# A change to a kernel

A Trainium2 kernel in raw Bass. Each change is traced through the code before it is run; then its result is given, and at the end why.

## The inputs

From the reference program:

~~~python
D_MODEL = 1024
BATCH = 1
SEQ = 512
DEPTH = 4
CHUNK = 64
QBLOCK = 128
ROPE_THETA = 10000.0
NORM_EPS = 1e-6
N_MIXERS = 3
A_HEADS = 8
A_QK_DIM = 64
A_V_DIM = 2 * A_QK_DIM
A_WIDTH = A_HEADS * A_V_DIM
A_QK_WIDTH = A_HEADS * 2 * A_QK_DIM
A_IN = 2 * A_QK_WIDTH + A_WIDTH + A_WIDTH
B_WIDTH = D_MODEL
B_CONV = 31
B_IN = 3 * B_WIDTH
C_HEADS = 8
C_NOPE = 128
C_ROPE = 64
C_QK = C_NOPE + C_ROPE
C_V = 128
C_Q_LORA = 256
C_KV_LORA = 128
C_WIDTH = C_HEADS * C_V
C_IN = C_Q_LORA + C_KV_LORA + C_ROPE + C_WIDTH
N_A = (DEPTH + 2) // 3
N_B = (DEPTH + 1) // 3
N_C = DEPTH // 3
DEPTH_2 = 1
EPS = 1e-6
POOL_WINDOWS = (2, 4, 8, 16)
POOL_WIDTH = D_MODEL
POOL_GROUP = POOL_WIDTH // len(POOL_WINDOWS)
LRU_WIDTH = D_MODEL
LRU_BLOCKS = 16
LRU_BLOCK = LRU_WIDTH // LRU_BLOCKS
CONV_WIDTH = 4
LRU_C = 8.0
SB_HEADS = 8
SB_HEAD_DIM = 128
SB_WIDTH = SB_HEADS * SB_HEAD_DIM
Q_BLOCK = 128
N_BRANCH = 3
IN_COLS = POOL_WIDTH + LRU_WIDTH + 3 * SB_WIDTH + N_BRANCH * D_MODEL
def setup_inputs(seed=0):
    out = dict(first_inputs(seed))
    for name, value in second_inputs(seed + 1).items():
        if name != "x":
            out[name + "_2"] = value
    return out
def setup_inputs(seed=0):
    import zlib
    import numpy as np
    out = dict(_drawn_inputs(seed))
    spreads = {}
    factors = {'a_norm_g': 4.236,
     'a_q_norm_g': 8.0,
     'a_k_norm_g': 8.0,
     'a_sub_norm_g': 8.0,
     'b_norm_g': 8.0,
     'b_b_in': 8.0,
     'b_conv_b': 8.0,
     'b_ln_g': 8.0,
     'b_ln_b': 8.0,
     'c_norm_g': 8.0,
     'c_cq_norm_g': 8.0,
     'c_ckv_norm_g': 8.0,
     'c_q_norm_g': 8.0,
     'c_k_norm_g': 8.0,
     'norm_mix_2': 20.537,
     'b_gate_2': 64.0,
     'b_rg_2': 200.0,
     'b_ig_2': 200.0,
     'q_norm_2': 61.849,
     'k_norm_2': 64.0,
     'norm_ffn_2': 20.483,
     'pool_scale_2': 6.674,
     'conv_b_2': 64.0}
    for name, (base, spread) in spreads.items():
        noise = np.random.default_rng([zlib.crc32(name.encode()), seed]).standard_normal(out[name].shape)
        drawn = base * np.exp(spread * noise) if base else spread * noise
        out[name] = __import__('jax').numpy.asarray(drawn.astype(out[name].dtype))
    for name, factor in factors.items():
        out[name] = (out[name] * factor).astype(out[name].dtype)
    return out
~~~

## The kernel

This version passes the check below. Parts that the changes do not touch are left out, as marked.

~~~python
import math
from contextlib import ExitStack
import numpy as np
import concourse.bass as bass
from concourse import mybir
F32 = mybir.dt.float32
F32R = mybir.dt.float32r
BF16 = mybir.dt.bfloat16
ACT = mybir.ActivationFunctionType
ALU = mybir.AluOpType
AX_X = mybir.AxisListType.X
P = 128
SEQ = 512
DM = 1024
DC = DM // P
QT = SEQ // P
HEADS = 8
TPB = 16
EPS = 1e-6
DFF = 2816
FC = DFF // P
CONV = 31
PE_TAPS = 7
LCONV = 4
WINDOWS = (2, 4, 8, 16)
MASKED = -2.0 ** 127
BLOCKS_HEADS = 2 * HEADS
BLOCKS_OUT = DC * DC // TPB
BLOCKS_CONV = 3 * DC * DC // TPB
BLOCKS_LATENT = 2 + 2 * (HEADS // 2)
BLOCKS_BRANCH = DC
BLOCKS_LRU = 3 * DC // 2
BLOCKS_UP = FC
BLOCKS_DOWN = 12
N_BLOCKS = (2 * (BLOCKS_HEADS + BLOCKS_OUT) + BLOCKS_CONV + BLOCKS_OUT + BLOCKS_LATENT + BLOCKS_OUT
            + BLOCKS_HEADS + BLOCKS_BRANCH + BLOCKS_LRU + BLOCKS_BRANCH + BLOCKS_OUT + BLOCKS_UP + BLOCKS_DOWN)
VECS = [
# ... lines 38 to 44 left out
VEC_AT = {}
for _n, _c in VECS:
    VEC_AT[_n] = (sum(c for _, c in VECS[:[n for n, _ in VECS].index(_n)]), _c)
N_VEC = sum(c for _, c in VECS)
TABLES = [("cos", SEQ), ("sin", SEQ), ("ident", P), ("mean128", P), ("mean64", P), ("turn", P),
          ("mask_chunk", P), ("mask_causal", P), ("inv_count", 4 * 16)]
TABLE_AT = {}
for _n, _c in TABLES:
    TABLE_AT[_n] = (sum(c for _, c in TABLES[:[n for n, _ in TABLES].index(_n)]), _c)
N_TABLE = sum(c for _, c in TABLES)
def build(nc: bass.Bass, w_stream, x_in, vec_in, table_in, w_pool_in, w_lru_in, out):
    with ExitStack() as ctx:
        sems = {}
        def S(name):
            if name not in sems:
                sems[name] = ctx.enter_context(nc.semaphore(name.replace(".", "_")))
            return sems[name]
        top = [(nc.sbuf_base + 31) // 32 * 32]
        def at(name, shape, dt=F32, offset=None):
            size = int(np.prod(shape[1:])) * (2 if dt == BF16 else 4)
            size = (size + 31) // 32 * 32
            if offset is None:
                offset = top[0]
                top[0] += size
            return nc.alloc_sbuf_tensor_at(name, list(shape), dt, offset=offset)
# ... lines 70 to 91 left out
        def V(name, c=0, n=1):
            a = VEC_AT[name][0] + c
            return vec[:, a:a + n] if isinstance(a, int) else vec[:, bass.ds(a, n)]
        def T(name):
            a, n = TABLE_AT[name]
            return tab[:, a:a + n]
# ... lines 98 to 100 left out
            def __init__(self, prefix, start=work):
                self.prefix, self.at = prefix, start
            def __call__(self, name, shape, dt=F32):
                size = int(np.prod(shape[1:])) * 4
                t = at(f"{self.prefix}_{name}", shape, dt, self.at)
                self.at += (size + 31) // 32 * 32
                assert self.at <= work_end, (self.prefix, name, self.at - work_end)
                return t
        def attention_area(kind, ai=0):
            A = Area(f"{kind}{ai}")
            b = {"y_hi": A("y_hi", [P, DC, SEQ], F32R), "y_lo": A("y_lo", [P, DC, SEQ], F32R)}
            if kind == "S":
                b["pool"] = A("pool", [P, DC, SEQ])
            names = ["qn", "kn", "sq_q", "sq_k", "q", "k", "v_t", "v", "out"]
            if kind == "A":
                names += ["rot1", "rot2", "gate", "sq_o"]
            if kind == "C":
                names += ["gate", "qrn", "q_rope", "k_rope"]
                b["sq_r"], b["rot2"], b["rot1"] = sq_x[0], sq_x[1], sq_sum
                b["cq_hi"], b["cq_lo"] = A("cq_hi", [P, 2, SEQ], F32R), A("cq_lo", [P, 2, SEQ], F32R)
                b["ckv_hi"], b["ckv_lo"] = A("ckv_hi", [P, SEQ], F32R), A("ckv_lo", [P, SEQ], F32R)
            factors = ["q", "k"] + (["q_rope", "k_rope"] if kind == "C" else [])
            for s in names:
                if s in factors:
                    b[s + "_lo"] = at(f"{kind}{ai}_{s}_lo", [P, SEQ], F32R, A.at)
                    b[s] = A(s, [P, SEQ])
                    b[s + "_hi"] = A(s + "_hi", [P, SEQ], F32R)
                else:
                    b[s] = A(s, [P, SEQ])
            b["root_q"], b["root_k"], b["root_o"], b["root_r"] = b["q"], b["k"], b["out"], b.get("rot2")
            n_p = {"A": 4, "C": 2, "S": 5}[kind]
            b["p"] = [A(f"p{i}", [P, SEQ - P if kind == "C" and i == 0 else SEQ]) for i in range(n_p)]
            b["w"] = A("w", [P, 1280])
            b["wt"] = A("wt", [P, 1280])
            b["neg_max"] = A("neg_max", [P, 8])
            b["sums"] = A("sums", [P, 8])
            b["rsum"] = A("rsum", [P, 8])
            b["gq"], b["gk"] = A("gq", [P, 2]), A("gk", [P, 2])
            if kind == "C":
                b["turn_q"], b["turn_k"] = V("a0_lq", 0, P), V("a0_lk", 0, P)
            if kind == "A":
                b["turn_q"], b["turn_k"] = A("turn_q", [P, P])[:], A("turn_k", [P, P])[:]
                b["sub_g"] = A("sub_g", [P, 1])
                b["lam"] = A("lam", [P, 8])
                b["lprod"] = A("lprod", [P, P])
# ... lines 146 to 150 left out
        B = {"y_hi": b_area("y_hi", [P, DC, SEQ], F32R), "y_lo": b_area("y_lo", [P, DC, SEQ], F32R),
# ... lines 152 to 161 left out
        M = {"lru_hi": s_area("lru_hi", [P, DC, SEQ], F32R), "lru_lo": s_area("lru_lo", [P, DC, SEQ], F32R),
# ... lines 163 to 170 left out
        F = {"hi": f_area("hi", [P, FC, SEQ], F32R), "lo": f_area("lo", [P, FC, SEQ], F32R),
             "up": f_area("up", [P, SEQ])}
        PB = ctx.enter_context(nc.psum_tensor("proj", [P, 4, SEQ], F32))
        AX = ctx.enter_context(nc.psum_tensor("aux", [P, 4, SEQ], F32))
# ... lines 175 to 189 left out
        N_OF = [(t + 1) * P for t in range(QT)]
        W_AT = [0, 128, 384, 768]
        WT_AT = [0, 512, 896, 1152]
        WT_COPY = [(0, 512), (512, 384), (896, 384)]
        class Steps:
            def __init__(self, eng, sem):
                self.eng, self.sem, self.base, self.n = eng, sem, 0, 0
            def __call__(self, ins):
                self.n += 1
                ins.then_inc(self.sem, 1)
                self.eng.wait_ge(self.sem, self.base + self.n)
            def behind(self, ins):
                self.n += 1
                ins.then_inc(self.sem, 1)
                self.eng.wait_ge(self.sem, self.base + self.n - 1)
            def all(self):
                self.eng.wait_ge(self.sem, self.base + self.n)
            def enter(self, i, per):
                self.saved, self.per = self.base + self.n, per
                self.base, self.n = self.saved + i * per, 0
            def leave(self, turns):
                assert self.n == self.per, (self.n, self.per)
                self.base, self.n = self.saved + turns * self.per, 0
# ... lines 213 to 215 left out
            def load(n, slot):
                sp.dma_start(w_raw[slot][:], w_stream[bass.ds(n, 1)].rearrange("a p f -> p (a f)"))\
                    .then_inc(S(f"raw_landed{slot}"), 16)
# ... lines 219 to 235 left out
            def split(slot, n, first):
                pool.wait_ge(S(f"raw_landed{slot}"), 16 * n + 16)
                for half in range(2):
                    tiles = slice(half * TPB // 2, (half + 1) * TPB // 2)
                    raw = w_raw[slot][:, tiles.start * P:tiles.stop * P]
                    hi, lo = (w[slot][:, tiles, :].rearrange("p t c -> p (t c)") for w in (w_hi, w_lo))
                    if not first:
                        pool.wait_ge(S(f"w_used{slot}"), 2 * n - 1 + half)
                        pool.sem_inc(S("halves_begun"), 1)
                    pool.tensor_scalar(hi, raw, 1.0, 0.0, ALU.mult, ALU.add).then_inc(S(f"w_rounded{slot}"), 1)
                    pool.wait_ge(S(f"w_rounded{slot}"), 2 * n + 1 + half)
                    pool.tensor_tensor(lo, raw, hi.bitcast(F32), ALU.subtract).then_inc(S(f"w_split{slot}"), 1)
# ... lines 248 to 255 left out
        def _(pe):
            def bank(b, n_used):
                if not (isinstance(n_used, int) and n_used == 0):
                    pe.wait_ge(S(f"bank_drained{b}"), n_used)
            def block_split(slot, n, half=1):
                pe.wait_ge(S(f"w_split{slot}"), 2 * n + 1 + half)
# ... lines 262 to 276 left out
            def h_ready(r):
                return lambda kc: pe.wait_ge(S("h_lo"), DC * r + kc + 1)
            def statistics(r):
                if r == 0:
                    pe.wait_ge(S("tab_landed"), 16)
                    pe.wait_ge(S("consts"), 3)
                pe.wait_ge(S("x_sum"), DC * (r + 1))
                pe.matmul(AX[:, 3, :], mean128, sq_sum[:], start=True, stop=True).then_inc(S("x_summed"), 1)
# ... lines 285 to 294 left out
                def product(out_ap, q, k, part, start):
                    for i_, (l, r_) in enumerate((("_hi", "_hi"), ("_lo", "_hi"), ("_hi", "_lo"))):
                        pe.matmul(out_ap, b[q + l][part, rows], b[k + r_][part, 0:N], start=(start and i_ == 0), stop=False)
# ... lines 298 to 311 left out
            def mix(kind, b, n, cur):
                pe.wait_ge(S("wt_copied"), 3 * n)
                if cur:
                    pe.wait_ge(S("k_ready"), n + 1)
                for kb in range(QT):
                    N = (QT - kb) * P
                    mm = pe.matmul(AX[:, 3, kb * P:SEQ], b["v"][:, kb * P:(kb + 1) * P],
                                   b["wt"][:, WT_AT[kb]:WT_AT[kb] + N], start=(kb == 0), stop=(kb == QT - 1))
                mm.then_inc(S("mixed"), 1)
            def out_sum(b, na):
                pe.wait_ge(S("o_squared"), na)
                pe.matmul(AX[:, 1, :], mean128, b["sq_o"][:], start=True, stop=True).then_inc(S("o_summed"), 1)
            def head(kind, b, n, na, wn, un, cur, prev, e=0, pair=None, r=None):
                first_h = h_ready(r) if r is not None else None
                if cur:
# ... lines 327 to 358 left out
                if cur:
# ... lines 360 to 369 left out
                    sums_of = mean64 if kind == "A" else mean128
                    pe.matmul(AX[:, 0, :], sums_of, b["sq_q"][:], start=True, stop=True).then_inc(S("q_summed"), 1)
                    if kind == "A":
                        pe.matmul(AX[:, 1, :], b["turn_q"], b["qn"][:], start=True, stop=True).then_inc(S("q_turned"), 1)
                    if kind == "C" and e == 0:
                        pe.wait_ge(S("qr_squared"), pair + 1)
                        pe.matmul(AX[:, 1, :], mean64, b["sq_r"][:], start=True, stop=True).then_inc(S("qr_summed"), 1)
                        pe.matmul(AX[:, 2, :], b["turn_q"], b["qrn"][:], start=True, stop=True).then_inc(S("qr_turned"), 1)
                    if kind == "C":
                        bank(2, un[2])
# ... lines 380 to 388 left out
                    if kind == "A":
                        pe.matmul(AX[:, 2, :], mean64, b["sq_k"][:], start=True, stop=True).then_inc(S("k_summed"), 1)
                        pe.matmul(AX[:, 3, :], b["turn_k"], b["kn"][:], start=True, stop=True).then_inc(S("k_turned"), 1)
                    else:
                        pe.matmul(AX[:, 3, :], mean128, b["sq_k"][:], start=True, stop=True).then_inc(S("k_summed"), 1)
                if cur:
                    bank(3, un[3])
# ... lines 396 to 398 left out
                    def last_tile(kcs):
                        mm = tile(PB[:, 3, :], 1, j0, *h, kcs, k1=7, frees=(0 if kind == "C" and e == 1 and kcs[0] == 0 else None))
                        if kcs[-1] == 7:
                            mm.then_inc(S("bank_ready3"), 1)
                    if not prev:
                        last_tile(K8)
                    else:
                        last_tile(K8[:5])
                        if late:
                            pe.wait_ge(S("qr_ready"), pair + 1)
                        turn_weights(kind, b, n, cur, (0, 1))
                        last_tile(K8[5:6])
# ... lines 411 to 414 left out
                    else:
                        pe.wait_ge(S("q_ready"), n + 1)
                    for j in range(QT):
                        mm = pe.transpose(AX[:, 0, j * P:(j + 1) * P], b["v_t"][:, j * P:(j + 1) * P], ident)
# ... lines 419 to 427 left out
            def turn_weights(kind, b, n, cur, groups):
                pe.wait_ge(S("weights"), 4 * n)
                frees = {"A": ["q_ready", "q_ready", "k_ready"], "C": ["q_ready", None, None], "S": ["q_ready", None, None]}[kind]
                for j in groups:
                    kbs = ((0,), (1,), (2, 3))[j]
                    if cur and frees[j]:
                        pe.wait_ge(S(frees[j]), n + 1)
                    for kb in kbs:
                        for t in range(kb, QT):
                            a = WT_AT[kb] - WT_COPY[j][0] + (t - kb) * P
                            mm = pe.transpose(AX[:, j, a:a + P], b["w"][:, W_AT[t] + kb * P:W_AT[t] + (kb + 1) * P], ident)
                    mm.then_inc(S("turned"), 1)
            def project_out(w0, u, y, y_wait, last_head=None, given=2):
                early = K8[:7] if last_head else []
# ... lines 442 to 472 left out
                    def pair_body(p, r_, first):
                        for e in range(2):
                            un = [u0[0] + 2 * p + e, u0[1] + 3 * p + (2 if e else 0), u0[2] + 2 * p + e, u0[3] + 2 * p + e]
                            head(kind, b, n0 + 2 * p + e, 0, w0 + p, un, True, not (first and e == 0), e, p, r_ if e == 0 else None)
# ... lines 477 to 498 left out
            def y_of(b, n_last):
                hi_lo = (lambda kc: b["y_hi"][:, kc, :], lambda kc: b["y_lo"][:, kc, :])
                return hi_lo, lambda kc: pe.wait_ge(S("y_lo"), n_last - HEADS + kc + 1)
            def attention_layer(kind, phase, b, r):
                last = heads(kind, phase, b, r)
                y, y_wait = y_of(b, HEAD0[phase] + HEADS)
                project_out(*plan[phase + "o"], y, y_wait, last, given=1)
# ... lines 506 to 552 left out
            pe.matmul(AX[:, 0, :], mean128, b["sq_q"][:], start=True, stop=False)
            pe.matmul(AX[:, 0, :], mean128, b["sq_k"][:], start=False, stop=True).then_inc(S("cin_summed"), 1)
            pe.wait_ge(S("cin_squared"), 3)
            pe.matmul(AX[:, 1, :], mean128, b["v"][:], start=True, stop=True).then_inc(S("cin_summed"), 1)
            pe.wait_ge(S("cin_squared"), 4)
            pe.matmul(AX[:, 2, :], mean64, b["sq_r"][:], start=True, stop=True).then_inc(S("cin_summed"), 1)
            pe.wait_ge(S("rstd_ready"), 3)
            pe.matmul(AX[:, 3, :], b["turn_k"], b["k"][:], start=True, stop=True).then_inc(S("cin_summed"), 1)
# ... lines 561 to 649 left out
        def _(act):
            step = Steps(act, S("scalar_step"))
            LOG_EXP = "natural_log_exp_and_others"
            act.preload_act_table_set(LOG_EXP)
            def inverse_root(y, squared, means, scale, event):
                step(act.activation(y, means, ACT.Ln, bias=eps[:], scale=scale))
                step(act.activation(y, y, ACT.Exp, scale=-0.5))
                act.activation(squared, y, ACT.Square).then_inc(S(event), 1)
            def prepare(r, norm, u=None):
                for m in range(DC):
                    if u is None:
                        act.wait_ge(S(f"x_landed{m // 4}"), 16)
                    else:
                        act.wait_ge(S(f"bank_drained{m % 4}"), u[m % 4] + m // 4 + 1)
                    act.activation(h_hi[:, m, :], x[:, m, :], ACT.Copy, scale=V(norm, m)).then_inc(S("h_hi"), 1)
                    if m >= 2:
                        act.wait_ge(S("x_sum"), DC * r + m - 1)
# ... lines 667 to 670 left out
            def head(kind, b, n, na, un, cur, prev, idx=None, e=0, pair=None):
# ... lines 672 to 692 left out
                def final_exp(t):
                    N = N_OF[t]
                    act.wait_ge(S("log_w"), 4 * na - 4 + t + 1)
                    act.activation(b["w"][:, W_AT[t]:W_AT[t] + N], b["p"][2 + t % 2][:, 0:N], ACT.Exp)\
                        .then_inc(S("weights"), 1)
                if cur:
                    act.wait_ge(S("bank_drained0"), un[0] + 1)
                    act.activation(b["sq_q"][:], b["qn"][:], ACT.Square).then_inc(S("q_squared"), 1)
                    if kind == "C" and e == 0:
                        act.wait_ge(S("bank_drained1"), un[1] + 1)
                        act.activation(b["sq_r"][:], b["qrn"][:], ACT.Square).then_inc(S("qr_squared"), 1)
                if prev:
                    for t in (0, 1):
# ... lines 706 to 709 left out
                if cur:
                    act.wait_ge(S("bank_drained1"), un[1] + (2 if kind == "C" and e == 0 else 1))
                    act.activation(b["sq_k"][:], b["kn"][:], ACT.Square).then_inc(S("k_squared"), 1)
                if prev:
                    for t in (2, 3):
# ... lines 715 to 718 left out
                if cur:
                    act.wait_ge(S("q_summed"), n + 1)
                    inverse_root(b["sq_q"][:], b["root_q"][:], AX[:, 0, :], 1.0, "q_rs")
                    if kind == "C" and e == 0:
                        act.wait_ge(S("qr_summed"), pair + 1)
                        inverse_root(b["sq_r"][:], b["root_r"][:], AX[:, 1, :], 1.0, "qr_rs")
                    act.wait_ge(S("k_summed"), n + 1)
                    k_sums = AX[:, 2, :] if kind == "A" else AX[:, 3, :]
                    inverse_root(b["sq_k"][:], b["root_k"][:], k_sums, 1.0, "k_rs")
                    if kind == "C" and e == 0:
                        act.wait_ge(S("qr_ready"), pair + 1)
                        act.activation(b["q_rope_hi"][:], b["q_rope"][:], ACT.Copy).then_inc(S("qr_hi"), 1)
                    act.wait_ge(S("q_ready"), n + 1)
                    act.activation(b["q_hi"][:], b["q"][:], ACT.Copy).then_inc(S("q_hi"), 1)
                if prev:
                    for j, (a, size) in enumerate(WT_COPY):
                        act.wait_ge(S("turned"), 3 * n - 3 + j + 1)
                        act.activation(b["wt"][:, a:a + size], AX[:, j, 0:size], ACT.Copy).then_inc(S("wt_copied"), 1)
                if cur:
                    act.wait_ge(S("k_ready"), n + 1)
                    act.activation(b["k_hi"][:], b["k"][:], ACT.Copy).then_inc(S("k_hi"), 1)
                if prev:
# ... lines 741 to 757 left out
                if cur and kind != "S":
                    act.wait_ge(S("bank_drained3"), un[3] + 1)
                    act.activation(b["gate"][:], b["gate"][:], ACT.Silu).then_inc(S("gate_act"), 1)
                    act.preload_act_table_set(LOG_EXP)
            def heads(kind, phase, b):
# ... lines 763 to 765 left out
                    def pair_body(p, first, per=None):
                        for e in range(2):
                            un = [u0[0] + 2 * p + e, u0[1] + 3 * p + (2 if e else 0), u0[2] + 2 * p + e, u0[3] + 2 * p + e]
                            head(kind, b, n0 + 2 * p + e, 0, un, True, not (first and e == 0), 2 * p + e - 1, e, p)
# ... lines 770 to 784 left out
            def lambda_exp(b, r):
                act.wait_ge(S("lam_dots"), r)
                act.activation(b["lam"][:, 2:4], b["lam"][:, 0:2], ACT.Exp).then_inc(S("lam_exp"), 1)
# ... lines 788 to 811 left out
            act.wait_ge(S("mean_summed"), 1)
            act.activation(B["mean"][:], AX[:, 0, :], ACT.Copy, scale=P / DM).then_inc(S("b_mean"), 1)
            act.preload_act_table_set(LOG_EXP)
            for c in range(DC):
# ... lines 816 to 819 left out
            act.wait_ge(S("b_summed"), DC)
            inverse_root(B["rs_v"][:], B["gn"][:], AX[:, 1, :], P / DM, "b_rs")
            for s_ in range(DC + 1):
                if s_ < DC:
                    act.wait_ge(S("b_normed"), s_ + 1)
                    act.activation(B["an" if s_ % 2 else "act"][:], B["conv"][:, s_, :], ACT.Silu,
                                   scale=V("b_ln_g", s_), bias=V("b_ln_b", s_)).then_inc(S("b_act"), 1)
                if s_ >= 1:
                    act.wait_ge(S("b_y"), s_)
                    act.activation(B["y_hi"][:, s_ - 1, :], B["conv"][:, s_ - 1, :], ACT.Copy).then_inc(S("b_y_hi"), 1)
            prepare(2, "c_norm", plan["Bo"][1])
            b, u0 = area["C", 0], plan["Ci"][1]
            for k, (sq, src) in enumerate([("sq_q", "qn"), ("sq_k", "kn"), ("v", "q"), ("sq_r", "k")]):
                act.wait_ge(S(f"bank_drained{k}"), u0[k] + 1)
                act.activation(b[sq][:], b[src][:], ACT.Square).then_inc(S("cin_squared"), 1)
            for j, (buf, root, scale) in enumerate([("sq_q", "out", 0.5), ("v", "v_t", 1.0), ("sq_r", "root_r", 1.0)]):
                act.wait_ge(S("cin_summed"), j + 1)
                inverse_root(b[buf][:], b[root][:], AX[:, j, :], scale, "cin_rs")
            act.wait_ge(S("k_rope"), 1)
            act.activation(b["k_rope_hi"][:], b["k_rope"][:], ACT.Copy).then_inc(S("kr_hi"), 1)
            for j, (dst, src) in enumerate([(b["cq_hi"][:, 0, :], "qn"), (b["cq_hi"][:, 1, :], "kn"), (b["ckv_hi"][:], "q")]):
                act.wait_ge(S("cin_val"), j + 1)
                act.activation(dst, b[src][:], ACT.Copy).then_inc(S("cin_hi"), 1)
            heads("C", "C", b)
            prepare(3, "a1_norm", plan["Co"][1])
            lambda_exp(area["A", 1], 2)
            heads("A", "A1", area["A", 1])
            prepare(4, "s_norm", plan["A1o"][1])
            step(act.activation(sp_u[:], V("s_lambda", 0, DC), ACT.Abs))
            act.activation(sp_u[:], sp_u[:], ACT.Exp, scale=-1.0).then_inc(S("lambda_exp"), 1)
            b = area["S", 0]
            heads("S", "S", b)
# ... lines 852 to 863 left out
            def load_lru(c, par):
                act.dma_start(M["w_lru"][par][:], w_lru_in[bass.ds(c, 1)].rearrange("a p g j -> p (a g) j"))\
                    .then_inc(S(f"lru_w_landed{par}"), 16)
            act.wait_ge(S("decay_ready"), 1)
            u0 = plan["S2b"][1]
            with act.Fori(0, 2) as i:
                step.enter(i, 8)
                for c in range(4):
# ... lines 872 to 874 left out
                    act.wait_ge(S(f"bank_drained{(k + 1) % 4}"), u0[(k + 1) % 4] + 3 * i + (k + 1) // 4 + 1)
                    act.activation(M["gate"][0][:], M["gate"][0][:], ACT.Sigmoid, bias=V("s_bgate", ch)).then_inc(S("s_gate"), 1)
                    act.wait_ge(S("lru_gates"), ch + 1)
                    step(act.activation(sq_x[0][:], AX[:, 0, :], ACT.Sigmoid, bias=V("s_brg", ch)))
# ... lines 879 to 882 left out
                    act.wait_ge(S("lru_q"), ch + 1)
                    act.activation(sq_x[0][:], M["gate"][1][:], ACT.Sqrt).then_inc(S("lru_m"), 1)
                    act.wait_ge(S("lru_h"), ch + 1)
                    act.activation(M["lru_hi"][:, ch, :], M["u"][:, LCONV - 1:], ACT.Copy).then_inc(S("lru_hi"), 1)
# ... lines 887 to 906 left out
        def _(v):
            step = Steps(v, S("vector_step"))
            TT, STT, TS = v.tensor_tensor, v.scalar_tensor_tensor, v.tensor_scalar
            def evacuate(b_, n_used, dst, scaled=True):
                v.wait_ge(S(f"bank_ready{b_}"), n_used + 1)
                ins = TT(dst, PB[:, b_, :], rstd[:], ALU.mult) if scaled else v.tensor_copy(dst, PB[:, b_, :])
                ins.then_inc(S(f"bank_drained{b_}"), 1)
            def constants():
                v.wait_ge(S("tab_landed"), 16)
                v.tensor_copy(ident_b[:], ident).then_inc(S("consts"), 1)
                v.tensor_copy(mask_chunk[:], T("mask_chunk")).then_inc(S("consts"), 1)
                v.tensor_copy(mask_causal[:], T("mask_causal")).then_inc(S("consts"), 1)
            def prepare(r, norm, u=None):
# ... lines 920 to 925 left out
                        TT(x[:, m, :], PB[:, m % 4, :], x[:, m, :], ALU.add).then_inc(S(f"bank_drained{m % 4}"), 1)
                    v.wait_ge(S("h_hi"), DC * r + m + 1)
                    STT(h_lo[:, m, :], x[:, m, :], V(norm, m), h_hi[:, m, :].bitcast(F32), ALU.mult, ALU.subtract)\
                        .then_inc(S("h_lo"), 1)
                    v.wait_ge(S("x_squared"), DC * r + m + 1)
                    if m == 0:
                        v.tensor_copy(sq_sum[:], sq_x[0][:]).then_inc(S("x_sum"), 1)
                    else:
                        v.wait_ge(S("x_sum"), DC * r + m)
                        TT(sq_sum[:], sq_sum[:], sq_x[m % 2][:], ALU.add).then_inc(S("x_sum"), 1)
                if r == 0:
                    constants()
                v.wait_ge(S("rstd_first"), r + 1)
                newton(rstd[:], sq_x[0][:], AX[:, 3, :], P / DM)
                TS(rstd[:], rstd[:], -0.5, None, ALU.mult).then_inc(S("rstd_ready"), 1)
            def rope(b, xn, g, turned, rs, dst, event, count):
                step(STT(b["rot1"][:], xn, g, cos, ALU.mult, ALU.mult))
                step(TT(b["rot2"][:], turned, sin, ALU.mult))
                step(TT(b["rot1"][:], b["rot1"][:], b["rot2"][:], ALU.add))
                TT(dst, b["rot1"][:], rs, ALU.mult).then_inc(S(event), 1)
                v.wait_ge(S(event), count)
            def newton(y, squared, means, scale=1.0, count=None):
                if scale != 1.0:
                    step(TS(y_mean[:], means, scale, None, ALU.mult))
                    means = y_mean[:]
                step(STT(squared, means, EPS, squared, ALU.add, ALU.mult))
                step(STT(y, squared, -3.0, y, ALU.add, ALU.mult))
            def head(kind, b, n, na, un, cur, prev, idx=None, e=0, pair=None, i=None):
                def row_max(t):
                    v.wait_ge(S("scores"), 4 * n - 4 + t + 1)
                    if kind == "A":
                        src, dst = AX[:, 2 * (t % 2):2 * (t % 2) + 2, 0:N_OF[t]], b["neg_max"][:, 2 * t:2 * t + 2]
                    else:
                        src, dst = AX[:, t, 0:N_OF[t]], b["neg_max"][:, 2 * t:2 * t + 1]
                    v.tensor_reduce(dst, src, AX_X, ALU.max, negate=True).then_inc(S("row_max"), 1)
                def weights(t):
                    N = N_OF[t]
                    w = b["w"][:, W_AT[t]:W_AT[t] + N]
                    v.wait_ge(S("scores_out"), 4 * n - 4 + t + 1)
                    if kind == "A":
                        p0, p1 = b["p"][2 * (t % 2)][:, 0:N], b["p"][2 * (t % 2) + 1][:, 0:N]
                        step(v.reciprocal(b["rsum"][:, 2 * t:2 * t + 2], b["sums"][:, 2 * t:2 * t + 2]))
                        step(TS(p1, p1, b["rsum"][:, 2 * t + 1:2 * t + 2], b["lam"][:, 4:5], ALU.mult, ALU.mult))
                        STT(w, p0, b["rsum"][:, 2 * t:2 * t + 1], p1, ALU.mult, ALU.add).then_inc(S("weights"), 1)
                    else:
                        step(v.reciprocal(b["rsum"][:, 2 * t:2 * t + 1], b["sums"][:, 2 * t:2 * t + 1]))
                        TS(w, b["p"][t % 2][:, 0:N], b["rsum"][:, 2 * t:2 * t + 1], None, ALU.mult).then_inc(S("weights"), 1)
                def stick(t):
                    N = N_OF[t]
                    z = AX[:, t, 0:N]
                    l, r_, c = (b["p"][j][:, 0:N] for j in (t % 2, 2 + t % 2, 4))
                    v.wait_ge(S("log1p"), 4 * na - 4 + t + 1)
                    step(STT(r_, z, 0.0, l, ALU.max, ALU.add))
                    rev = r_[:, ::-1]
                    step(v.tensor_tensor_scan(c[:, ::-1], rev, rev, 0.0, ALU.add, ALU.max))
                    TT(r_, z, c, ALU.subtract).then_inc(S("log_w"), 1)
# ... lines 982 to 993 left out
                        row_max(1)
                        weights(0)
                        weights(1)
                if cur:
                    evacuate(1, un[1] + (1 if kind == "C" and e == 0 else 0), b["kn"][:], kind != "C")
                if prev:
                    if kind == "S":
                        stick(2)
                        stick(3)
                    else:
                        row_max(2)
                        row_max(3)
                        weights(2)
                        weights(3)
                if cur:
                    v.wait_ge(S("q_rs"), n + 1)
                    newton(b["sq_q"][:], b["root_q"][:], AX[:, 0, :])
                    if kind == "A":
                        v.wait_ge(S("q_turned"), na + 1)
                        rope(b, b["qn"][:], b["gq"][:, 0:1], AX[:, 1, :], b["sq_q"][:], b["q"][:], "q_ready", n + 1)
                    else:
                        STT(b["q"][:], b["qn"][:], b["gq"][:, 0:1], b["sq_q"][:], ALU.mult, ALU.mult).then_inc(S("q_ready"), 1)
                    if kind == "C" and e == 0:
                        v.wait_ge(S("qr_rs"), pair + 1)
                        v.wait_ge(S("qr_turned"), pair + 1)
                        newton(b["sq_r"][:], b["root_r"][:], AX[:, 1, :])
                        rope(b, b["qrn"][:], b["gq"][:, 1:2], AX[:, 2, :], b["sq_r"][:], b["q_rope"][:], "qr_ready", pair + 1)
                    evacuate(2, un[2], b["v_t"][:], kind != "C")
                    v.wait_ge(S("k_rs"), n + 1)
                    newton(b["sq_k"][:], b["root_k"][:], AX[:, 2 if kind == "A" else 3, :])
                    if kind == "A":
                        v.wait_ge(S("k_turned"), na + 1)
                        rope(b, b["kn"][:], b["gk"][:, 0:1], AX[:, 3, :], b["sq_k"][:], b["k"][:], "k_ready", n + 1)
                    else:
                        STT(b["k"][:], b["kn"][:], b["gk"][:, 0:1], b["sq_k"][:], ALU.mult, ALU.mult)\
                            .then_inc(S("k_ready"), 1)
                    if kind == "C" and e == 0:
                        v.wait_ge(S("qr_hi"), pair + 1)
                        TT(b["q_rope_lo"][:], b["q_rope"][:], b["q_rope_hi"][:].bitcast(F32), ALU.subtract).then_inc(S("qr_lo"), 1)
                    v.wait_ge(S("q_hi"), n + 1)
                    TT(b["q_lo"][:], b["q"][:], b["q_hi"][:].bitcast(F32), ALU.subtract).then_inc(S("q_lo"), 1)
                    v.wait_ge(S("k_hi"), n + 1)
                    TT(b["k_lo"][:], b["k"][:], b["k_hi"][:].bitcast(F32), ALU.subtract).then_inc(S("k_lo"), 1)
                if prev:
                    if kind == "A":
                        v.wait_ge(S("o_rs"), na)
                        newton(b["sq_o"][:], b["root_o"][:], AX[:, 1, :])
                        TT(b["out"][:], AX[:, 3, :], b["sq_o"][:], ALU.mult).then_inc(S("out_free"), 1)
                        v.wait_ge(S("out_free"), na + b["layer"] + 1)
                        v.wait_ge(S("gate_act"), n)
                        STT(b["out"][:], b["out"][:], b["sub_g"][:], b["gate"][:], ALU.mult, ALU.mult).then_inc(S("out"), 1)
                    if kind == "C":
                        v.wait_ge(S("mixed"), n)
                        v.wait_ge(S("gate_act"), n)
                        TT(b["out"][:], AX[:, 3, :], b["gate"][:], ALU.mult).then_inc(S("out"), 1)
                    if kind == "S":
                        v.wait_ge(S("y_hi"), n)
# ... lines 1051 to 1063 left out
                    def pair_body(p, first):
                        for e in range(2):
                            un = [u0[0] + 2 * p + e, u0[1] + 3 * p + (2 if e else 0), u0[2] + 2 * p + e, u0[3] + 2 * p + e]
                            head(kind, b, n0 + 2 * p + e, 0, un, True, not (first and e == 0), 2 * p + e - 1, e, p)
# ... lines 1068 to 1166 left out
            prepare(2, "c_norm", plan["Bo"][1])
            b, u0 = area["C", 0], plan["Ci"][1]
            step(TS(b["gq"][:, 0:1], V("c_qn_g"), -0.5 * 192 ** -0.5, None, ALU.mult))
            step(TS(b["gq"][:, 1:2], V("c_qr_g"), -0.5 * 192 ** -0.5, None, ALU.mult))
            step(TS(b["gk"][:, 0:1], V("c_kn_g"), -0.5, None, ALU.mult))
            step(TS(b["gk"][:, 1:2], V("c_kr_g"), -0.5, None, ALU.mult))
            step(TS(b["turn_q"], turn, b["gq"][:, 1:2], None, ALU.mult))
            step(TS(b["turn_k"], turn, b["gk"][:, 1:2], None, ALU.mult))
            v.wait_ge(S("rstd_ready"), 3)
            for k, dst in enumerate(["qn", "kn", "q", "k"]):
                evacuate(k, u0[k], b[dst][:])
            for j, (buf, g, rs) in enumerate([("qn", V("c_cq_g", 0), "sq_q"), ("kn", V("c_cq_g", 1), "sq_q"),
                                              ("q", V("c_ckv_g"), "v")]):
                v.wait_ge(S("cin_rs"), (1, 1, 2)[j])
                if j != 1:
                    newton(b[rs][:], b["v_t" if j else "out"][:], AX[:, j // 2, :], (0.5, None, 1.0)[j])
                    step(TS(b[rs][:], b[rs][:], -0.5, None, ALU.mult))
                STT(b[buf][:], b[buf][:], g, b[rs][:], ALU.mult, ALU.mult).then_inc(S("cin_val"), 1)
            v.wait_ge(S("cin_rs"), 3)
            v.wait_ge(S("cin_summed"), 4)
            newton(b["sq_r"][:], b["root_r"][:], AX[:, 2, :])
            rope(b, b["k"][:], b["gk"][:, 1:2], AX[:, 3, :], b["sq_r"][:], b["k_rope"][:], "k_rope", 1)
            v.wait_ge(S("kr_hi"), 1)
            TT(b["k_rope_lo"][:], b["k_rope"][:], b["k_rope_hi"][:].bitcast(F32), ALU.subtract).then_inc(S("kr_lo"), 1)
            for j, (src, hi, lo) in enumerate([("qn", b["cq_hi"][:, 0, :], b["cq_lo"][:, 0, :]),
                                               ("kn", b["cq_hi"][:, 1, :], b["cq_lo"][:, 1, :]),
                                               ("q", b["ckv_hi"][:], b["ckv_lo"][:])]):
                v.wait_ge(S("cin_hi"), j + 1)
                TT(lo, b[src][:], hi.bitcast(F32), ALU.subtract).then_inc(S("cin_lo"), 1)
            heads("C", "C", b)
            prepare(3, "a1_norm", plan["Co"][1])
            differential(area["A", 1], 1, 3)
            v.wait_ge(S("rstd_ready"), 4)
            heads("A", "A1", area["A", 1])
            prepare(4, "s_norm", plan["A1o"][1])
            b = area["S", 0]
            step(TS(b["gq"][:, 0:1], V("s_qg"), -0.5 * P ** -0.5, None, ALU.mult))
            step(TS(b["gk"][:, 0:1], V("s_kg"), -0.5, None, ALU.mult))
            recurrence_decay()
# ... lines 1206 to 1209 left out
            for g, w in enumerate(WINDOWS):
# ... lines 1211 to 1231 left out
                for j in range(2):
                    m = 2 * g + j
                    v.wait_ge(S("s_gate"), m + 1)
                    v.wait_ge(S(f"bank_ready{2 * j + 1}"), u0[2 * j + 1] + g + 1)
                    TT(merged[:, m, :], PB[:, 2 * j + 1, :], M["gate"][j][:], ALU.mult).then_inc(S(f"bank_drained{2 * j + 1}"), 1)
            step(v.memset(M["u"][:, 0:LCONV - 1], 0.0))
            u0 = plan["S2b"][1]
            with v.Fori(0, 2) as i:
                step.enter(i, 4 * 7)
                for c in range(4):
# ... lines 1242 to 1264 left out
                    v.wait_ge(S(f"bank_ready{(k + 2) % 4}"), used(k + 2) + 1)
                    TT(gate, PB[:, (k + 2) % 4, :], gate, ALU.mult).then_inc(S(f"bank_drained{(k + 2) % 4}"), 1)
                    v.wait_ge(S(f"bank_drained{(k + 2) % 4}"), used(k + 2) + 1)
                    step(TT(merged[:, ch, :], merged[:, ch, :], gate, ALU.add))
            step.leave(2)
            u0 = plan["S4"][1]
            with v.Fori(0, 4) as i:
                for j in range(2):
                    evacuate(2 * j, u0[2 * j] + i, M["gate"][j][:])
                for j in range(2):
                    m = 2 * i + j
                    v.wait_ge(S("s_gate"), 16 + m + 1)
                    v.wait_ge(S(f"bank_ready{2 * j + 1}"), u0[2 * j + 1] + i + 1)
                    TT(M["gate"][j][:], PB[:, 2 * j + 1, :], M["gate"][j][:], ALU.mult).then_inc(S(f"bank_drained{2 * j + 1}"), 1)
                    v.wait_ge(S(f"bank_drained{2 * j + 1}"), u0[2 * j + 1] + i + 1)
                    TT(merged[:, m, :], merged[:, m, :], M["gate"][j][:], ALU.add).then_inc(S("m_val"), 1)
                for j in range(2):
                    m = 2 * i + j
# ... lines 1283 to 1306 left out
def kernel(**inputs):
# ... lines 1308 to 1312 left out
    def column(w, m):
        for kc in range(w.shape[0] // P):
            tiles.append(w[kc * P:(kc + 1) * P, m * P:(m + 1) * P])
    def columns(w, at):
        column(w[:, at:at + P], 0)
    def pad(count):
        tiles.extend([np.zeros((P, P), f32)] * count)
    def whole(w):
        for m in range(w.shape[1] // P):
            column(w, m)
    def differential(j):
        for head in range(HEADS):
            for part in range(4):
                column(n["a_w_in"][j], part * HEADS + head)
        whole(n["a_w_out"][j])
# ... lines 1328 to 1336 left out
    rope = w[:, 3 * P:3 * P + 64]
# ... lines 1338 to 1375 left out
    def put(name, a):
        at, count = VEC_AT[name]
        vec[:, at:at + count] = a
    def chunks(a):
        return a.reshape(-1, P).T
    def twice(a):
        return np.concatenate([a, a])[:, None]
# ... lines 1383 to 1414 left out
    def put_table(name, a):
        at, count = TABLE_AT[name]
        table[:, at:at + count] = a
# ... lines 1418 to 1444 left out
    for name, a in [("w_stream", w_stream), ("x_in", x), ("vec_in", vec), ("table_in", table),
                    ("w_pool_in", w_pool), ("w_lru_in", w_lru)]:
        arrays[name] = np.ascontiguousarray(a)
        args.append(nc.dram_tensor(name, a.shape, F32, kind="ExternalInput").ap())
    args.append(nc.dram_tensor("out", (P, DC, SEQ), F32, kind="ExternalOutput").ap())
# ... lines 1450 to 1453 left out
~~~

## The check

Each version is built for the chip and then run in the instruction-level simulator with its race detector on. The run must end, and the outputs must be finite and agree with the reference within bounds. A version can fail by a data race, a semaphore race, a deadlock, NaN or inf, wrong values, a read of memory that it has not written, or a refusal by the build. The simulator fills memory that was never written with NaN and refuses most reads of bytes that still belong to an earlier tile.

## Change 1, to the kernel above

~~~diff
--- before.py
+++ after.py
@@ -127,7 +127,7 @@
                     b[s + "_hi"] = A(s + "_hi", [P, SEQ], F32R)
                 else:
                     b[s] = A(s, [P, SEQ])
-            b["root_q"], b["root_k"], b["root_o"], b["root_r"] = b["q"], b["k"], b["out"], b.get("rot2")
+            b["root_q"], b["root_k"], b["root_o"], b["root_r"] = b["q"], b["k"], b["out"], b.get("v_t")
             n_p = {"A": 4, "C": 2, "S": 5}[kind]
             b["p"] = [A(f"p{i}", [P, SEQ - P if kind == "C" and i == 0 else SEQ]) for i in range(n_p)]
             b["w"] = A("w", [P, 1280])
@@ -938,10 +938,12 @@
                 v.wait_ge(S("rstd_first"), r + 1)
                 newton(rstd[:], sq_x[0][:], AX[:, 3, :], P / DM)
                 TS(rstd[:], rstd[:], -0.5, None, ALU.mult).then_inc(S("rstd_ready"), 1)
-            def rope(b, xn, g, turned, rs, dst, event, count):
+            def rope(b, xn, g, turned, rs, root, means, dst, event, count, rs_event, rs_count):
                 step(STT(b["rot1"][:], xn, g, cos, ALU.mult, ALU.mult))
                 step(TT(b["rot2"][:], turned, sin, ALU.mult))
                 step(TT(b["rot1"][:], b["rot1"][:], b["rot2"][:], ALU.add))
+                v.wait_ge(S(rs_event), rs_count)
+                newton(rs, root, means)
                 TT(dst, b["rot1"][:], rs, ALU.mult).then_inc(S(event), 1)
                 v.wait_ge(S(event), count)
             def newton(y, squared, means, scale=1.0, count=None):
@@ -1006,25 +1008,26 @@
                         weights(2)
                         weights(3)
                 if cur:
-                    v.wait_ge(S("q_rs"), n + 1)
-                    newton(b["sq_q"][:], b["root_q"][:], AX[:, 0, :])
                     if kind == "A":
                         v.wait_ge(S("q_turned"), na + 1)
-                        rope(b, b["qn"][:], b["gq"][:, 0:1], AX[:, 1, :], b["sq_q"][:], b["q"][:], "q_ready", n + 1)
-                    else:
+                        rope(b, b["qn"][:], b["gq"][:, 0:1], AX[:, 1, :], b["sq_q"][:], b["root_q"][:], AX[:, 0, :],
+                             b["q"][:], "q_ready", n + 1, "q_rs", n + 1)
+                    else:
+                        v.wait_ge(S("q_rs"), n + 1)
+                        newton(b["sq_q"][:], b["root_q"][:], AX[:, 0, :])
                         STT(b["q"][:], b["qn"][:], b["gq"][:, 0:1], b["sq_q"][:], ALU.mult, ALU.mult).then_inc(S("q_ready"), 1)
                     if kind == "C" and e == 0:
-                        v.wait_ge(S("qr_rs"), pair + 1)
                         v.wait_ge(S("qr_turned"), pair + 1)
-                        newton(b["sq_r"][:], b["root_r"][:], AX[:, 1, :])
-                        rope(b, b["qrn"][:], b["gq"][:, 1:2], AX[:, 2, :], b["sq_r"][:], b["q_rope"][:], "qr_ready", pair + 1)
+                        rope(b, b["qrn"][:], b["gq"][:, 1:2], AX[:, 2, :], b["sq_r"][:], b["root_r"][:], AX[:, 1, :],
+                             b["q_rope"][:], "qr_ready", pair + 1, "qr_rs", pair + 1)
                     evacuate(2, un[2], b["v_t"][:], kind != "C")
-                    v.wait_ge(S("k_rs"), n + 1)
-                    newton(b["sq_k"][:], b["root_k"][:], AX[:, 2 if kind == "A" else 3, :])
                     if kind == "A":
                         v.wait_ge(S("k_turned"), na + 1)
-                        rope(b, b["kn"][:], b["gk"][:, 0:1], AX[:, 3, :], b["sq_k"][:], b["k"][:], "k_ready", n + 1)
-                    else:
+                        rope(b, b["kn"][:], b["gk"][:, 0:1], AX[:, 3, :], b["sq_k"][:], b["root_k"][:], AX[:, 2, :],
+                             b["k"][:], "k_ready", n + 1, "k_rs", n + 1)
+                    else:
+                        v.wait_ge(S("k_rs"), n + 1)
+                        newton(b["sq_k"][:], b["root_k"][:], AX[:, 3, :])
                         STT(b["k"][:], b["kn"][:], b["gk"][:, 0:1], b["sq_k"][:], ALU.mult, ALU.mult)\
                             .then_inc(S("k_ready"), 1)
                     if kind == "C" and e == 0:
@@ -1184,8 +1187,8 @@
                 STT(b[buf][:], b[buf][:], g, b[rs][:], ALU.mult, ALU.mult).then_inc(S("cin_val"), 1)
             v.wait_ge(S("cin_rs"), 3)
             v.wait_ge(S("cin_summed"), 4)
-            newton(b["sq_r"][:], b["root_r"][:], AX[:, 2, :])
-            rope(b, b["k"][:], b["gk"][:, 1:2], AX[:, 3, :], b["sq_r"][:], b["k_rope"][:], "k_rope", 1)
+            rope(b, b["k"][:], b["gk"][:, 1:2], AX[:, 3, :], b["sq_r"][:], b["root_r"][:], AX[:, 2, :],
+                 b["k_rope"][:], "k_rope", 1, "cin_rs", 3)
             v.wait_ge(S("kr_hi"), 1)
             TT(b["k_rope_lo"][:], b["k_rope"][:], b["k_rope_hi"][:].bitcast(F32), ALU.subtract).then_inc(S("kr_lo"), 1)
             for j, (src, hi, lo) in enumerate([("qn", b["cq_hi"][:, 0, :], b["cq_lo"][:, 0, :]),
~~~

### Trace

1. The diff, hunk by hunk.
 - `attention_area`: `b["root_r"]` changes from `b.get("rot2")` to `b.get("v_t")`. No buffer is added, and offsets stay the same. In area C, `rot2` is `sq_x[1]`, while `v_t` is its own [P, 512] F32 tile.
 - `rope`: gains `root`, `means`, `rs_event`, `rs_count`. The three rot1/rot2 steps now come before the wait on the root event and before `newton`.
 - VectorE `head`: the waits on `q_rs`, `qr_rs` and `k_rs` move into `rope` for kind A and for the C rotary query. The `else` branches keep wait and `newton` together. AX banks 0 to 3 are touched.
 - C input section: `newton(b["sq_r"], b["root_r"], AX[:, 2, :])` moves into `rope`, with `cin_rs` at 3.

2. Why `root_r` had to move. `rope` now writes `b["rot2"]` before `newton` reads `root`. If `root_r` were still `rot2`, the second step would destroy the squares. With `v_t` that collision is gone. The new question is who else uses `v_t` in area C.

3. Kind A, query, first head (n = 0, na = 0). VectorE waits for `q_turned` >= 1, then reads `qn`, `AX[:, 1, :]`, `cos`, `sin`. Is `qn` complete, given that the `q_rs` wait is now later? PE issues the `q_summed` matmul on `sq_q` and then the turn matmul on `qn`. ScalarE wrote `sq_q` from `qn` after `bank_drained0`. The Trainium skill's tensor engine page says matmuls complete in program order, so `q_turned` comes after `q_summed`, whose input was derived from a drained `qn`. The wait immediately before PE's `q_summed` matmul is left out, but that matmul's operand is itself the derived square. The read of `qn` is ordered by that chain.

4. Kind A, reuse of banks. PE reuses AX bank 0 and bank 1 after `q_ready`, and bank 2 after `k_ready` (`frees`), and `mix` writes bank 3 after `k_ready`. Both `newton` and the turned read still precede the `TT(dst, ...)` that increments the event. A simultaneous ScalarE read of bank 0 (`q_summed`) and VectorE read of bank 1 are in different banks. For the key, ScalarE reads bank 2 and VectorE reads bank 3, again apart. No bank is shared here.

5. Kind A, local values. `root_q` is `b["q"]`; `newton` updates it, then reads it into `rs` with a `step` after each instruction, and the last `TT` overwrites `q`. In a middle head, n = 3, the waits are `q_rs` 4 and `k_rs` 4, the same numbers as before. `rot1` is rewritten by the key's rope only after `v.wait_ge(S(event), count)` for the query. The last head is alike. The product is unchanged algebraically, and all added operands are SBUF with at most one PSUM tensor input per instruction: `STT(squared, means, EPS, squared)` has means alone in PSUM, and `TT(rot2, turned, sin)` has turned alone. These are legal.

6. Kind C heads, e = 0, pair 0. ScalarE now writes `v_t` through `inverse_root(b["sq_r"][:], b["root_r"][:], AX[:, 1, :], 1.0, "qr_rs")`. VectorE waits `qr_rs` 1 inside `rope`, runs `newton`, and only afterwards does `evacuate(2, un[2], b["v_t"][:], ...)`. So the value tile overwrites the squares after their last, stepped read.

7. Could ScalarE in pair 1 overwrite head 1's `v_t` before PE has transposed it? ScalarE first waits `qr_summed` >= 2. That matmul is issued by PE in head 2, behind head 1's `pe.transpose(AX[:, 0, ...], b["v_t"]...)`. Matmuls, transposes included, complete in order on PE, so the transposes are over. The same holds for pair 3, with `qr_summed` 4. This closes.

8. C heads, bank use: VectorE reads turned values from AX bank 2 while ScalarE may read bank 0, 1 or 3. PE's reuse of banks 1 and 2 for prior weights follows `pe.wait_ge(S("qr_ready"), pair + 1)` on the late path. The line defining `late` is left out; `qr_ready` itself is still incremented last, after both the bank 2 read and the bank 1 read.

9. C input section, ScalarE. The loop is `[("sq_q", "out", 0.5), ("v", "v_t", 1.0), ("sq_r", "root_r", 1.0)]`, each with `inverse_root(b[buf], b[root], ...)`, and the signature is `(y, squared, ...)`.
 - j = 0: after `cin_summed` 1, y = `sq_q`, squares into `out`; `cin_rs` = 1.
 - j = 1: after `cin_summed` 2, y = `v`, squares into `v_t`; `cin_rs` = 2.
 - j = 2: after `cin_summed` 3, y = `sq_r`, squares into `root_r`, which is now also `v_t`; `cin_rs` = 3.
 Before the change j = 2 wrote `sq_x[1]`, a different tile.

10. Same section, VectorE. For its loop index j = 2 it does `v.wait_ge(S("cin_rs"), 2)` and then `newton(b["v"], b["v_t"], AX[:, 1, :], 1.0)`. That reads `v_t`, writes `v_t` in place (`STT(squared, means, EPS, squared, ...)`), then reads `v_t` again for `v`. Does anything hold ScalarE's j = 2 square until these finish?

11. ScalarE's only cross-engine wait at j = 2 is `cin_summed` 3. PE produces the third increment from `pe.matmul(AX[:, 2, :], mean64, b["sq_r"]...)` after `cin_squared` 4, which ScalarE itself raised before its loop began. The preceding PE wait visible there is `cin_squared` 3. `rstd_ready` 3 stands only before the matmul that gives `cin_summed` 4, and precedes this VectorE loop anyway. `cin_val` and VectorE's step semaphore are waited on nowhere in this chain. ScalarE first waits for `cin_val` after `k_rope`, later still.

12. So the accesses are: ScalarE writes `v_t` a second time, and VectorE reads and writes the same 2 KiB per partition of `v_t`, with no edge from VectorE to ScalarE. VectorE's wait for 2 is met by the first write and does not cover the second. ScalarE needs only Ln, Exp and Square between `cin_rs` 2 and the overwrite. Meanwhile VectorE still has the j = 0 `newton` with its scale step, a further scaling and two `STT`s before it reaches `v_t`. Overlap or early overwrite is likely. The compressed key-value root would be computed from the rotary key's squares, and the in-place update would be lost or damage `root_r` for `newton(sq_r, ...)`.

13. Remaining place: the rope call at `k_rope` waits `cin_rs` 3 and `cin_summed` 4 already, so its inner wait is redundant and harmless. `rot2` = `sq_x[1]` is no longer written there by ScalarE, and VectorE's write is before its own stepped read. Counting for `Steps.enter` in loops is unaffected, because each moved `newton` still contributes its two steps to the head body, so the per-turn totals hold.

14. Weighing. The only fault met is the shared `v_t` in the C input section; wrong values would follow from it, but the unordered pair itself exists on every schedule and a race detector would meet it first. The reordered ropes in the A and C heads appear ordered. The forecast is a data race between ScalarE's third `inverse_root` square and VectorE's `newton` on `v_t`.

Verdict before the run: it fails with a data race (chance of passing: 4 in 100).

### Result

The version failed with a data race.

~~~text
RaceCondition: Single-core race (core 0)
WRITE(C0_v_t_161) without proper synchronization with prior op WRITE(C0_v_t_161) which is DVE instruction #703, but this WRITE is only synchronized with DVE instructions through #696.
Prior Instruction I-8676 : DVE TensorScalarPtr wait:S[cin_rs]>=2 out=[dt.float32@C0_v_t_161_set:[[512, 128], [1, 512]]] in=[dt.float32@aux_set+512:[[2048, 128], [1, 512]], 0.000001, dt.float32@C0_v_t_161_set:[[512, 128], [1, 512]]] op0=AluOpType.add reverse0=False op1=AluOpType.mult reverse1=False apply_transpose=False is_tensor_scalar_addr=False is_scalar_tensor_tensor=True is_tensor_tensor_scan=False negate_second_output=False  update:S[vector_step]++1
Current Instruction I-5859 : ACT Activation wait:S[scalar_step]>=62 out=[dt.float32@C0_v_t_161_set:[[512, 128], [1, 512]]] in=[dt.float32@sq_x0_64_set:[[512, 128], [1, 512]], 0, 1, 0] func=ActivationFunctionType.Square  update:S[cin_rs]++1
~~~

## Trying a fix

Steps 9 to 12 found it: I-8676, DVE #703, is `newton`'s in-place update of `v_t`; I-5859 is ScalarE's third Square, covered only through #696. A repair can order that Square after `newton`'s last `v_t` read; `cin_val` 3 follows it and needs no other tile.

~~~diff
--- before.py
+++ after.py
@@ -835,4 +835,6 @@
             for j, (buf, root, scale) in enumerate([("sq_q", "out", 0.5), ("v", "v_t", 1.0), ("sq_r", "root_r", 1.0)]):
                 act.wait_ge(S("cin_summed"), j + 1)
+                if j == 2:
+                    act.wait_ge(S("cin_val"), 3)
                 inverse_root(b[buf][:], b[root][:], AX[:, j, :], scale, "cin_rs")
             act.wait_ge(S("k_rope"), 1)
~~~

The third `cin_val` increment sits behind both steps of the `v_t` `newton`, so the Square can no longer meet them. VectorE reaches that count on `cin_rs` 1 and 2 alone, so no cycle forms, and no step count or space changes. The remaining risk is a second fault in the heads: ScalarE's per-pair write of `v_t` relies on the earlier head's transposes lying before `qr_summed` on TensorE, with some waits left out. That order looks likely to hold. Chance of passing: 87 in 100.

The patched version passed the check.

The run confirms that the `cin_val` wait closes the race and that no second fault shows; a chip was not tried. The patch cures the fault and keeps the whole change. It orders slightly more than the fault needs: the third Ln and Exp now wait too, though only the Square touches `v_t`. "On `cin_rs` 1 and 2 alone" is too narrow: VectorE also waits for `rstd_ready` 3 and the bank counts first. The forecast on the heads rested partly on left-out lines.

## Why change 1 failed

The rule that decides the case is in the code and the message: two engines' accesses to the same bytes, at least one of them a write, must be ordered through semaphores, here from VectorE's last use back to ScalarE's next write. In the original kernel `root_r` was `rot2`, which in area C is `sq_x[1]`, so the two roots never shared a tile.

The Trainium skill's architecture overview calls unsynchronized concurrent access to the same memory a real hazard, so a chip is exposed too; whether values come out damaged there was not tried.

The trace in hindsight. The forecast was right. Steps 9 to 12 decided it, and they hold.

Step 12's "Overlap or early overwrite is likely" was a guess at timing. The message shows missing order, not damaged data.

Step 8 left the definition of `late` unseen. The wait before the `q_summed` matmul is not printed either, as step 3 says. The patched version keeps the reordered ropes and `root_r` = `v_t` in the heads, and it passed, so the simulator met no fault there; the pass does not prove each argument that rests on left-out lines.

To carry over. When a scratch alias is pointed at another tile, list every phase that uses either name. For each producer loop that fills several scratch tiles in turn, check that a later write to the same bytes is ordered, directly or through other engines, after the last use of the earlier one.
